# A change to a kernel

A Trainium2 kernel in Tile for eight cores. Each change is traced through the code before it is run; then its result is given, and at the end why.

## The inputs

From the reference program:

~~~python
D_MODEL = 1024
BATCH = 1
SEQ = 256
DEPTH = 2
CTX_LEN = 256
GRID_W = 64
N_MIXERS = 2
FFN_DIM = 2816
N_FOURIER_GROUPS = 4
FOURIER_GROUP_DIM = D_MODEL // N_FOURIER_GROUPS
RET_HEADS = 4
RET_QK_DIM = D_MODEL // RET_HEADS
RET_V_DIM = 2 * D_MODEL // RET_HEADS
RET_QK_TOTAL = RET_HEADS * RET_QK_DIM
RET_V_TOTAL = RET_HEADS * RET_V_DIM
RET_IN_DIM = 2 * RET_QK_TOTAL + 2 * RET_V_TOTAL
RET_CHUNK = 128
ROPE_BASE = 10000.0
N_MOD = 9
NORM_EPS = 1e-6
N_FOURIER_LAYERS = (DEPTH + N_MIXERS - 1) // N_MIXERS
N_RET_LAYERS = DEPTH // N_MIXERS
kernel_name = "hybrid_fourier_retention_prefix_dit"
_drawn_inputs = setup_float32
def setup_float32(seed: int = 0) -> dict:
    key = jax.random.key(0)
    ks = jax.random.split(key, 16)
    f32 = jnp.float32
    base_rate = -np.log(1.0 - 2.0 ** (-5.0 - np.arange(RET_HEADS, dtype=np.float32)))
    base_rate = jnp.asarray(base_rate, dtype=f32)
    return {
        "x": jax.random.normal(ks[0], (BATCH, SEQ, D_MODEL), f32),
        "c": jax.random.normal(ks[1], (BATCH, D_MODEL), f32),
        "ctx": jax.random.normal(ks[2], (BATCH, CTX_LEN, D_MODEL), f32),
        "c_ctx": jax.random.normal(ks[3], (D_MODEL,), f32),
        "ada_w": jax.random.normal(ks[4], (DEPTH, D_MODEL, N_MOD * D_MODEL), f32) * (0.5 * D_MODEL ** -0.5),
        "ada_b": jax.random.normal(ks[5], (DEPTH, N_MOD * D_MODEL), f32) * 0.01,
        "norm_g": 1.0 + 0.02 * jax.random.normal(ks[6], (DEPTH, 3, D_MODEL), f32),
        "final_g": 1.0 + 0.02 * jax.random.normal(ks[7], (D_MODEL,), f32),
        "ffn_w_gate": jax.random.normal(ks[8], (DEPTH, 2, D_MODEL, FFN_DIM), f32) * D_MODEL ** -0.5,
        "ffn_w_up": jax.random.normal(ks[9], (DEPTH, 2, D_MODEL, FFN_DIM), f32) * D_MODEL ** -0.5,
        "ffn_w_down": jax.random.normal(ks[10], (DEPTH, 2, FFN_DIM, D_MODEL), f32) * FFN_DIM ** -0.5,
        "four_w": jax.random.normal(ks[11], (N_FOURIER_LAYERS, D_MODEL, D_MODEL), f32) * D_MODEL ** -0.5,
        "four_b": jax.random.normal(ks[12], (N_FOURIER_LAYERS, D_MODEL), f32) * 0.01,
        "ret_w_in": jax.random.normal(ks[13], (N_RET_LAYERS, D_MODEL, RET_IN_DIM), f32) * D_MODEL ** -0.5,
        "ret_w_out": jax.random.normal(ks[14], (N_RET_LAYERS, RET_V_TOTAL, D_MODEL), f32) * RET_V_TOTAL ** -0.5,
        "ret_decay": base_rate * (1.0 + 0.05 * jax.random.normal(ks[15], (N_RET_LAYERS, 2, RET_HEADS), f32)),
    }
def setup_float32(seed=0):
    import zlib
    import numpy as np
    out = dict(_drawn_inputs(seed))
    spreads = {}
    factors = {'ada_b': 3.777, 'norm_g': 5.184, 'final_g': 7.761, 'four_b': 40.283}
    for name, (base, spread) in spreads.items():
        noise = np.random.default_rng([zlib.crc32(name.encode()), seed]).standard_normal(out[name].shape)
        drawn = base * np.exp(spread * noise) if base else spread * noise
        out[name] = __import__('jax').numpy.asarray(drawn.astype(out[name].dtype))
    for name, factor in factors.items():
        out[name] = (out[name] * factor).astype(out[name].dtype)
    return out
def setup_inputs():
    return {k: jnp.asarray(v).astype(jnp.bfloat16) for k, v in setup_float32(0).items()}
~~~

## The kernel

This version passes the check below. Parts that the changes do not touch are left out, as marked.

~~~python
import math
import numpy as np
import ml_dtypes
import concourse.bass as bass
from concourse import mybir
BF = mybir.dt.bfloat16
F32 = mybir.dt.float32
U16 = mybir.dt.uint16
I32 = mybir.dt.int32
ALU = mybir.AluOpType
ACT = mybir.ActivationFunctionType
AX = mybir.AxisListType
ALLC = ("core_a", "core_b", "hbm")
GROUPS = [list(range(8))]
EPS = 1e-6
RS_WINDOW = 5.0
AG_WINDOW = 1.6
def input_shard_spec():
    return {
        "c": (None, ALLC),
        "c_ctx": (ALLC,),
        "ada_w": (None, ALLC, None),
# ... lines 23 to 46 left out
    def __init__(self, s, t0, n, tag, name):
        self.s, self.t0, self.n, self.tag, self.name = s, t0, n, tag, name
        self.nh = n // 128
        self.pay = n + 2 + 2 * self.nh
def kernel(tc, ins, outs):
    with tc.manual_schedule(
        engines={
            mybir.EngineType.PE,
            mybir.EngineType.DVE,
            mybir.EngineType.Activation,
            mybir.EngineType.SP,
        }
    ):
        emit(tc, ins, outs)
def emit(tc, ins, outs):
# ... lines 62 to 65 left out
    L = Str(0, 0, 256, "0", "lat")
    C = Str(1, 0, 256, "1", "ctx")
    H = [Str(0, 0, 128, "h0", "lat"), Str(0, 128, 128, "h1", "ctx")]
    with (
        tc.sbuf_pool(name="w", bufs=1) as wp,
        tc.sbuf_pool(name="act", bufs=2) as ap_,
        tc.psum_pool(name="pgu", bufs=2) as pgu,
        tc.psum_pool(name="pdn", bufs=2) as pdn,
        tc.psum_pool(name="pm", bufs=2) as pm,
    ):
        NCST = 128 + 2 * 512 + 512
        cst = wp.tile([128, NCST], BF, name="cst")
        rows0 = wp.tile([24, 128], BF, name="rows0")
        rows = wp.tile([32, 128], BF, name="rows")
        cpt = wp.tile([128, 2], BF, name="cpt")
        xn = [wp.tile([128, 2, 1024], BF, name=f"xn{s}", tag=f"xw{s}") for s in range(2)]
        xin = [wp.tile([128, 2, 128], BF, name=f"xin{s}") for s in range(2)]
        wg = [[wp.tile([128, 8, 352], BF, name=f"wg{l}{j}", tag="wg", bufs=2) for j in range(2)] for l in range(2)]
        wu = [[wp.tile([128, 8, 352], BF, name=f"wu{l}{j}", tag="wu", bufs=2) for j in range(2)] for l in range(2)]
        wd = [[wp.tile([128, 3, 1024], BF, name=f"wd{l}{j}", tag="wd", bufs=2) for j in range(2)] for l in range(2)]
        wf = wp.tile([128, 8, 128], BF, name="wf")
        scr = wp.tile([128, 2, 512], F32, tag="xw0", name="scr0")
        scr2 = wp.tile([128, 2, 512], F32, tag="xw1", name="scr2")
        wvo = wp.tile([128, 8, 256], BF, tag="xw0", name="wvo")
        wo = wp.tile([128, 2, 1024], BF, tag="xw1", name="wo")
        dec = wp.tile([128, 2], BF, name="dec")
        ADA = {"0": (0, 0, 2), "A": (0, 2, 5), "B": (0, 5, 9), "C": (1, 0, 9)}
        adk0 = wp.tile([128, 2 * 1024], BF, name="adk0")
        adkA = wp.tile([128, 3 * 1024], BF, tag="wr", name="adkA")
        adkB = wp.tile([128, 4 * 1024], BF, tag="adk", name="adkB")
        adkC = wp.tile([128, 9 * 1024], BF, tag="adk", name="adkC")
        wr = wp.tile([128, 8, 4, 256], BF, tag="wr", name="wr")
# ... lines 98 to 105 left out
        def load(out_ap, in_ap, dep=None):
            i = nc.sync.dma_start(out=out_ap, in_=in_ap)
            if dep is not None:
                tc.add_manual_dep(i.ins, dep.ins.name, sync_dep, reason="load window")
            return i
        Q = []
        def put(us, out_ap, in_ap):
            Q.append((us, out_ap, in_ap))
        def pump(dep, budget):
            while Q and Q[0][0] <= budget:
                us, o_, i_ = Q.pop(0)
                load(o_, i_, dep)
                dep = None
                budget -= us
        def put_ada(g):
            l, m0, m1 = ADA[g]
            for m in range(m0, m1):
                put(0.78, adk[g][:, (m - m0) * 1024 : (m - m0 + 1) * 1024], ins["ada_w"][l][:, m * 1024 : m * 1024 + 1024])
        def put_gu(l, j, which):
            w, name = ((wg, "ffn_w_gate"), (wu, "ffn_w_up"))[which]
            src = ins[name][l, j].rearrange("(k p) f -> p k f", p=128)
            for h in range(2):
                put(1.07, w[l][j][:, 4 * h : 4 * h + 4, :], src[:, 4 * h : 4 * h + 4, :])
        def put_down(l, j):
            src = ins["ffn_w_down"][l, j]
            for k in range(2):
                put(0.78, wd[l][j][:, k, :], src[128 * k : 128 * k + 128, :])
            put(0.59, wd[l][j][0:96, 2, :], src[256:352, :])
        def put_x(s):
            src = ins[("x", "ctx")[s]][0].rearrange("(t p) d -> p t d", p=128)
            for h in range(2):
                put(0.78, xn[s][:, h, :], src[:, h, :])
        rows_zero = wp.tile([128, 1], BF, name="rows_zero")
# ... lines 139 to 144 left out
        dummy = wp.tile([128, 1], BF, name="dummy")
# ... lines 146 to 155 left out
        ones = wp.tile([128, 1], BF, name="ones")
        nc.vector.memset(ones[:], 1.0)
        zero = wp.tile([128, 1], BF, name="zero")
        nc.vector.memset(zero[:], 0.0)
        dif = wp.tile([128, 2, 256], BF, name="dif")
        nc.gpsimd.iota(
            dif[:], [[-128, 2], [1, 256]], base=0, channel_multiplier=-1, allow_small_or_imprecise_dtypes=True
        )
        difT = dif[:].rearrange("p t i -> p (t i)")
        blank = wp.tile([128, 256], BF, name="blank")
        nc.gpsimd.memset(blank[:], 0.0)
        def warm(n):
            ps = pm.tile([128, 256], F32, tag="m", name="ps_warm")
            for _ in range(n):
                nc.tensor.matmul(ps[:], blank[:, 0:128], blank[:], skip_group_check=True)
        st = {}
        rowT = wp.tile([128, 32], F32, name="rowT")
        xT = [wp.tile([128, 256], F32, name=f"xT{s}") for s in range(2)]
        mod = wp.tile([128, 2, 9, 2], F32, name="mod")
        gsc = wp.tile([128, 2, 3, 2], F32, name="gsc")
        shb = wp.tile([128, 2, 3, 2], BF, name="shb")
        def finish_mod(l, m):
            j, kind = divmod(m, 3)
            if kind == 0:
                nc.vector.tensor_copy(shb[:, l, j, :], mod[:, l, m, :])
            elif kind == 1:
                g = rowT[:, 18 + 3 * l + j : 19 + 3 * l + j]
                nc.vector.tensor_scalar(gsc[:, l, j, :], mod[:, l, m, :], 1.0, g, ALU.add, ALU.mult)
            elif j != 1:
                nc.vector.tensor_scalar(mod[:, l, m, :], mod[:, l, m, :], 0.5, None, ALU.mult)
        def ada_matmuls(g, mid=None):
            l, m0, m1 = ADA[g]
            n = m1 - m0
            ps = pm.tile([128, 8, n, 2], F32, tag="m", name="ps_adk")
            for m in range(n):
                for r in range(8):
                    c0 = m * 1024 + r * 128
                    nc.tensor.matmul(ps[:, r, m, :], adk[g][:, c0 : c0 + 128], cps[:])
            if mid is not None:
                mid()
            raw = ap_.tile([128, 8, n * 4], U16, tag="adas", name="adas", bufs=1)
            i = nc.vector.tensor_copy(raw[:].bitcast(F32), ps[:].rearrange("p r m s -> p r (m s)"))
            return raw, i
        def exchange(raw, rec, stream, **pattern):
            with tc.collective(replica_groups=GROUPS, shared_outs=[rec], sems=1, stream=stream) as cc:
                (recv,) = cc.sems
                inc = cc.remote_dma_broadcast_einops(rec, raw, remote_sem=recv, **pattern)
                cc.wait_inc(recv, inc, acquire=[rec])
        GATHER = dict(repeat="R p f -> S p R f")
        A2A = dict(rearrange="R p S f -> S p R f")
        def ada_partial(g, mid=None):
            raw, i = ada_matmuls(g, mid)
            rec = ap_.tile(list(raw.shape), U16, tag="adar", name="adar", bufs=1)
            exchange(raw[:], rec[:], "ada", **A2A)
            return rec
        def ada_finish(g, rec):
            l, m0, m1 = ADA[g]
            n = m1 - m0
            tot = ap_.tile([128, n, 2], F32, tag="adat", name="adat", bufs=1)
            nc.vector.tensor_reduce(
                tot[:].rearrange("p m s -> p (m s)"),
                rec[:].bitcast(F32).rearrange("p r c -> p c r"),
                AX.X,
                ALU.add,
            )
            bias = rowT[:, 9 * l + m0 : 9 * l + m1].unsqueeze(2).to_broadcast([128, n, 2])
            nc.vector.tensor_tensor(mod[:, l, m0:m1, :], tot[:], bias, ALU.add)
            for m in range(m0, m1):
                finish_mod(l, m)
        def ev_tile(S):
            return ap_.tile([128, 8, S.pay], U16, bufs=2 if S.n == 256 else 1, tag=f"every{S.tag}", name="every")
        def broadcast(S, raw):
            e = ev_tile(S)
            exchange(raw[:], e[:], S.name, **GATHER)
            return e[:].bitcast(BF)
        def all_to_all(S, send, dep, w=RS_WINDOW):
            rec = ap_.tile([128, 8, S.n], BF, bufs=1, tag=f"rec{S.tag[-1]}", name="rec")
            exchange(send[:], rec[:], S.name, **A2A)
            pump(dep, w)
            return rec
        class Gather:
            def __init__(self, S, l, j, both=False, split=False):
                self.S, self.split = S, split
                s, x = S.s, xT[S.s][:, S.t0 : S.t0 + S.n]
                self.raw = ap_.tile([128, S.pay], U16, tag=f"pay{S.tag}", name="pay")
                pay = self.raw[:].bitcast(BF)
                self.sq = ap_.tile([128, S.n], BF, tag=f"sq{S.tag}", name="sq")
                nc.vector.tensor_copy(pay[:, S.n : S.n + 2], shb[:, l, j, 0:2] if both else shb[:, l, j, s : s + 1].to_broadcast([128, 2]))
                nc.scalar.activation(out=self.sq[:], in_=x, func=ACT.Square)
                self.dep = nc.vector.tensor_scalar(pay[:, 0 : S.n], x, gsc[:, l, j, s : s + 1], None, ALU.mult)
                if split:
                    self.ev = ap_.tile(
                        [128, 8, S.n + 2], U16, bufs=2 if S.n == 256 else 1, tag=f"every{S.tag}", name="every"
                    )
                    exchange(self.raw[:, 0 : S.n + 2], self.ev[:], S.name, **GATHER)
            def send(self, w):
                S = self.S
                ps = pm.tile([128, S.nh], F32, tag="m", name="ps_ssq")
                for h in range(S.nh):
                    nc.tensor.matmul(ps[:, h : h + 1], self.sq[:, 128 * h : 128 * h + 128], ones[:])
                if self.split:
                    ssq = ap_.tile([128, 2 * S.nh], U16, tag=f"ssq{S.tag}", name="ssq")
                    dep = nc.vector.tensor_scalar(ssq[:].bitcast(F32), ps[:], 128.0 * EPS, None, ALU.add)
                    rec = ap_.tile([128, 8, 2 * S.nh], U16, tag=f"ssr{S.tag}", name="ssr")
                    exchange(ssq[:], rec[:], "ssq" + S.name, **GATHER)
                    st["ssq", S.tag] = rec
                    pump(dep, w)
                    return self.ev[:].bitcast(BF)
                dep = nc.vector.tensor_scalar(
                    self.raw[:, S.n + 2 :].bitcast(F32), ps[:], 128.0 * EPS, None, ALU.add
                )
                e = broadcast(S, self.raw)
                pump(dep, w)
                return e
        def rsqrt_steps(outs_, x, n, tag):
            w = ap_.tile([128, 3, n], F32, tag=f"rs{tag}", name="rs")
            y, t, p = w[:, 0, :], w[:, 1, :], w[:, 2, :]
            def a():
                nc.vector.tensor_scalar(y.bitcast(I32), x.bitcast(I32), -0.5, 1597463007.0, ALU.mult, ALU.add)
            def b():
                if n <= 2:
                    for h in range(n):
                        c = slice(h, h + 1)
                        nc.vector.scalar_tensor_tensor(t[:, c], y[:, c], x[:, c], y[:, c], ALU.mult, ALU.mult)
                else:
                    nc.vector.tensor_tensor(t, y, y, ALU.mult)
                    nc.vector.tensor_tensor(t, t, x, ALU.mult)
            def c():
                nc.vector.scalar_tensor_tensor(p, t, -10.0 / 3.0, t, ALU.add, ALU.mult)
            def d():
                for o_ in outs_:
                    nc.vector.scalar_tensor_tensor(o_, p, 5.0, y, ALU.add, ALU.mult)
            return a, b, c, d
        def rsqrt(outs_, x, n, tag):
            for f in rsqrt_steps(outs_, x, n, tag):
                f()
        def ssq_total(S, ev):
            q = ap_.tile([128, S.nh], F32, tag=f"q{S.tag}", name="q")
            rec = st.pop(("ssq", S.tag), None)
            src = ev[:, :, S.n + 2 :] if rec is None else rec[:]
            src = src.bitcast(F32).rearrange("p r h -> p h r")
            nc.vector.tensor_reduce(q[:], src, AX.X, ALU.add)
            return q
        def inv_rms(S, q, f32=False, bf=True):
            r = ap_.tile([128, S.nh], F32, tag=f"r{S.tag}", name="r") if f32 else None
            rb = ap_.tile([128, S.nh], BF, tag=f"rb{S.tag}", name="rb") if bf else None
            rsqrt([t[:] for t in (rb, r) if t is not None], q[:], S.nh, S.tag)
            return r, rb
        def rms_rows(S, rb):
            rr = ap_.tile([128, S.n + 1], F32, tag=f"rr{S.tag}", bufs=1, name="rr")
            nc.vector.memset(rr[:, S.n : S.n + 1], 1.0)
            ps = pm.tile([128, S.n], F32, tag="m", name="ps_r")
            for h in range(S.nh):
                nc.tensor.matmul(
                    ps[:, 128 * h : 128 * h + 128], rb[:, h : h + 1].to_broadcast([128, 128]), ident
                )
            nc.scalar.copy(rr[:, 0 : S.n], ps[:])
            return rr
        FT = ((0, 128), (128, 128), (256, 96))
        def proj(ps, w, ev, n):
            for k in range(8):
                nc.tensor.matmul(ps, w(k), ev[:, k, 0:n], start=k == 0, stop=k == 7)
        def run(hooks, *key):
            if hooks and key in hooks:
                hooks[key]()
        def ffn_in(S, l, j, ev, hooks=None, rb=None, gates_first=False):
            n = S.n
            a = ap_.tile([128, 3, n], BF, tag=f"a{S.tag}", bufs=1, name="a")
            rr = None
            early = rb is not None
            if rb is None:
                rb = inv_rms(S, ssq_total(S, ev))[1]
            pgs, pus = {}, {}
            def gate(i):
                f0, fn = FT[i]
                pgs[i] = pgu.tile([128, n + 1], F32, tag="g", name="pg")
                proj(pgs[i][0:fn, :], lambda k: wg[l][j][:, k, f0 : f0 + fn], ev, n + 1)
            def up(i):
                f0, fn = FT[i]
                pus[i] = pgu.tile([128, n + 1], F32, tag="u", name="pu")
                proj(pus[i][0:fn, :], lambda k: wu[l][j][:, k, f0 : f0 + fn], ev, n + 1)
            tgs, sgs = {}, {}
            def silu(i):
                fn = FT[i][1]
                tg = ap_.tile([128, n + 1], F32, tag=f"tg{n}", name="tg")
                sgs[i] = ap_.tile([128, n], BF, tag=f"sg{n}", name="sg", bufs=3)
                nc.vector.tensor_tensor(tg[0:fn, :], pgs[i][0:fn, :], rr[0:fn, :], ALU.mult)
                nc.scalar.activation(
                    out=sgs[i][0:fn, :], in_=tg[0:fn, 0:n], func=ACT.Silu, bias=tg[0:fn, n : n + 1]
                )
            for i, (f0, fn) in enumerate(FT):
                if i not in pgs:
                    gate(i)
                if i == 0 and (n == 256 or early):
                    rr = rms_rows(S, rb)
                    if gates_first:
                        gate(1)
                        silu(0)
                        gate(2)
                        silu(1)
                run(hooks, "g", i)
                up(i)
                if i == 0 and not (n == 256 or early):
                    rr = rms_rows(S, rb)
                run(hooks, "m", i)
                if i not in sgs:
                    silu(i)
                run(hooks, "s", i)
                tu = ap_.tile([128, n + 1], F32, tag=f"tu{n}", name="tu")
                nc.vector.tensor_tensor(tu[0:fn, :], pus[i][0:fn, :], rr[0:fn, :], ALU.mult)
                run(hooks, "t", i)
                nc.vector.scalar_tensor_tensor(
                    a[0:fn, i, :], tu[0:fn, 0:n], tu[0:fn, n : n + 1], sgs[i][0:fn, :], ALU.add, ALU.mult
                )
                run(hooks, "a", i)
                if gates_first and i == 0:
                    silu(2)
            return a
        def ffn_out(S, l, j, a, hooks=None):
            n = S.n
            send = ap_.tile([128, 8, n], BF, tag=f"send{S.tag[-1]}", name="send", bufs=1)
            cp = [pdn.tile([128, 2, n], F32, tag="d", name="pd") for q in range(2)]
            cp += [pgu.tile([128, 2, n], F32, tag=t, name="pd") for t in "gu"]
            def mm(q, e, i, order=None):
                d = 2 * q + e
                f0, fn = FT[i]
                nc.tensor.matmul(
                    cp[q][:, e, :],
                    wd[l][j][0:fn, i, 128 * d : 128 * d + 128],
                    a[0:fn, i, :],
                    start=order == 0,
                    stop=order == 1,
                    skip_group_check=True,
                )
            for q in range(3):
                for e in range(2):
                    mm(q, e, 0, 0 if e == 0 else None)
                    mm(q, e, 1)
                if q == 1:
                    run(hooks, "o", 0)
            for q in range(3):
                for e in range(2):
                    mm(q, e, 2, 1 if e else None)
                if q == 1:
                    nc.vector.tensor_copy(send[:, 2:4, :], cp[1][:])
                    run(hooks, "o", 1)
                else:
                    nc.scalar.copy(send[:, 2 * q : 2 * q + 2, :], cp[q][:])
            run(hooks, "o", 2)
            for e in range(2):
                for i in range(3):
                    mm(3, e, i, 0 if e + i == 0 else 1 if e + i == 3 else None)
            dep = nc.scalar.copy(send[:, 6:8, :], cp[3][:])
            run(hooks, "o", 3)
            return send, dep
        def rs(S, l, j, a, hooks=None, w=RS_WINDOW):
            st["rec", S.tag] = all_to_all(S, *ffn_out(S, l, j, a, hooks), w)
        def add_terms(S, l, j):
            t, s = S.tag, S.s
            x = xT[s][:]
            gate = mod[:, l, 6 * j + 2, s : s + 1]
            def a1():
                rec = st["rec", t]
                st["s1", t] = ap_.tile([128, 4, 256], BF, tag=f"s1{t}", name="s1", bufs=1)
                nc.vector.tensor_tensor(st["s1", t][:], rec[:, 0:4, :], rec[:, 4:8, :], ALU.add)
            def a2():
                st["s2", t] = ap_.tile([128, 2, 256], BF, tag=f"s2{t}", name="s2", bufs=1)
                nc.vector.tensor_tensor(st["s2", t][:], st["s1", t][:, 0:2, :], st["s1", t][:, 2:4, :], ALU.add)
            def a3(e):
                nc.vector.scalar_tensor_tensor(x, st["s2", t][:, e, :], gate, x, ALU.mult, ALU.add)
            return a1, a2, lambda: a3(0), lambda: a3(1)
        def gather(S, l, j, both=False, split=False):
            def f():
                st["g", S.tag] = Gather(S, l, j, both, split)
            return f
        def send(S, w=AG_WINDOW):
            def f():
                ev[S.tag] = st["g", S.tag].send(w)
            return f
        def seq(*fs):
            def f():
                for g in fs:
                    g()
            return f
        lg = wp.tile([128, 4], F32, name="lg")
        nlgb = wp.tile([128, 1], F32, name="nlgb")
        masks = wp.tile([128, 4, 256], BF, name="masks")
        mb, me0, me1, me2 = scr[:, 0, :], scr[:, 1, :], scr2[:, 0, :], scr2[:, 1, :]
        def masks_pre0():
            nc.vector.tensor_scalar(lg[:, 2:4], dec[:], -1.0, None, ALU.mult)
            nc.vector.tensor_tensor(lg[:, 0:2], lg[:, 2:4], dec[:], ALU.min)
            nc.vector.tensor_scalar(nlgb[:], lg[:, 1:2], -1.0, None, ALU.mult)
            nc.vector.tensor_scalar(lg[:, 2:4], lg[:, 0:2], 256.0, None, ALU.mult)
        def masks_pre1():
            nc.vector.tensor_scalar(mb, difT, 0.0, lg[:, 1:2], ALU.min, ALU.mult)
            nc.vector.tensor_scalar(me0, difT, 0.0, lg[:, 0:1], ALU.max, ALU.mult)
        def masks_pre2():
            nc.vector.tensor_tensor(me0, me0, mb, ALU.subtract)
        def masks_exp0():
            nc.scalar.activation(out=me0, in_=me0, func=ACT.Exp)
        def masks_exp():
            nc.scalar.activation(out=me1, in_=difT, func=ACT.Exp, scale=lg[:, 0:1], bias=lg[:, 2:3])
            nc.scalar.activation(out=me2, in_=difT, func=ACT.Exp, scale=nlgb[:], bias=lg[:, 3:4])
        def masks_post0():
            for h in range(2):
                blk = me0[:, 256 * h + 128 * h : 256 * h + 128 * h + 128]
                nc.vector.tensor_tensor(blk, blk, ident, ALU.add)
            nc.vector.tensor_scalar(
                masks[:, 0:2, :].rearrange("p h t -> p (h t)"), me0, 1.0 / 16.0, None, ALU.mult
            )
        def masks_post1():
            nc.vector.tensor_tensor(me1, me1, me2, ALU.add)
            nc.vector.tensor_scalar(
                masks[:, 2:4, :].rearrange("p h t -> p (h t)"), me1, 1.0 / 16.0, None, ALU.mult
            )
        cps = wp.tile([128, 2], BF, name="cps")
        nc.scalar.activation(out=cps[:], in_=cpt[:], func=ACT.Silu)
        warm(11)
        raw0, first = ada_matmuls("0")
        rec0 = ap_.tile([128, 8, 8, 8], U16, tag="adar0", name="adar0", bufs=1)
        exchange(raw0[:].rearrange("p r c -> p (r c)"), rec0[:].rearrange("p s r c -> p s (r c)"), "ada", **GATHER)
        put_gu(0, 0, 1)
        put_down(0, 0)
        put_x(1)
        put_ada("A")
        pump(first, 100.0)
        pid = nc.sync.partition_id()
        my = bass.ds(pid * 128, 128)
        for s, n in enumerate(("x", "ctx")):
            load(xin[s][:], ins[n][0].rearrange("(t p) d -> p t d", p=128)[:, :, my])
        load(rows[0:18, :], ins["ada_b"][:, :].rearrange("l (m x) -> (l m) x", m=9)[:, my])
        load(rows[18:24, :], ins["norm_g"][:, :, :].rearrange("l j d -> (l j) d")[:, my])
        load(rows[24:25, :], ins["final_g"][:].unsqueeze(0))
        load(rows[25:26, :], ins["four_b"][:, :])
        put_ada("B")
        pump(None, 100.0)
        put(1.46, wf[:], ins["four_w"][0].rearrange("(k p) e -> p k e", p=128))
        put(0.78, cst[:, 128:1152], table[:, 128:1152])
        put_gu(0, 1, 0)
        last = Q.pop()
        put_ada("C")
        Q.append(last)
        put_gu(0, 1, 1)
        put_down(0, 1)
        put_gu(1, 0, 0)
        put_gu(1, 0, 1)
        put_down(1, 0)
        wri = ins["ret_w_in"][0].rearrange("(k p) f -> p k f", p=128)
        head = pid // 2
        def put_wr(t, c0):
            for h in range(2):
                put(0.78, t[:, 4 * h : 4 * h + 4, :], wri[:, 4 * h : 4 * h + 4, bass.ds(c0, 256)])
# ... lines 508 to 518 left out
        def natural(S):
            s = S.s
            pst = [(pm if s else pdn).tile([128, 4, 256], BF, tag="m" if s else "d", name="ps_x") for _ in range(2)]
# ... lines 522 to 526 left out
            q = ap_.tile([128, 2], F32, tag=f"q{S.tag}", name="q")
            for h in range(2):
                junk = ap_.tile([128, 1024], BF, tag="junk", name="junk", bufs=1)
                nc.scalar.activation(out=junk[:], in_=xn[s][:, h, :], func=ACT.Square, accum_out=q[:, h : h + 1])
            return pst, q
        def natural_r(S, q):
            rb = ap_.tile([128, S.nh], BF, tag=f"rb{S.tag}", name="rb")
            eps = lambda: nc.vector.tensor_scalar(q[:], q[:], 1024.0 * EPS, None, ALU.add)
            return rb, [eps, *rsqrt_steps([rb[:]], q[:], S.nh, S.tag)]
        def first_ev(S, pst, steps):
            e = ev_tile(S)
            eb = e[:].bitcast(BF)
            for k in range(8):
                src, g = pst[k % 2][:, k // 2, :], gf[:, k, S.s : S.s + 1]
                if k % 2:
                    nc.scalar.activation(out=eb[:, k, 0:256], in_=src, func=ACT.Copy, scale=g)
                else:
                    nc.vector.tensor_scalar(eb[:, k, 0:256], src, g, None, ALU.mult)
                if k == 0:
                    nc.vector.tensor_copy(eb[:, :, 256:257], sh0[:, :, S.s : S.s + 1])
                if k % 2 == 0 and steps:
                    steps.pop(0)()
            while steps:
                steps.pop(0)()
            return eb
        ps = pm.tile([128, 24], BF, tag="m", name="ps_rows")
        nc.tensor.transpose(ps[:], rows0[:], cst[0:24, 0:24])
        rowT0 = wp.tile([128, 24], F32, name="rowT0")
# ... lines 555 to 557 left out
        warm(8)
        rb, steps = natural_r(L, q)
        tot0 = wp.tile([128, 8, 2, 2], F32, name="tot0")
        nc.vector.tensor_reduce(
# ... lines 562 to 570 left out
        gf = wp.tile([128, 8, 2], F32, name="gf")
# ... lines 572 to 575 left out
        ev = {"0": first_ev(L, pst, steps)}
        masks_pre0()
        def own_rows():
            ps = pm.tile([128, 32], BF, tag="m", name="ps_rows")
            nc.tensor.transpose(ps[:], rows[:], cst[0:32, 0:32])
            nc.vector.tensor_copy(rowT[:], ps[:])
            nc.vector.tensor_copy(fg[:], rowT[:, 24:25])
            nc.vector.tensor_scalar(rowT[:, 18:24], rowT[:, 18:24], 12.0, None, ALU.mult)
        def own_x(s):
            ps = pm.tile([128, 2, 128], BF, tag="m", name="ps_x")
            for h in range(2):
                nc.tensor.transpose(ps[:, h, :], xin[s][:, h, :], ident)
            nc.scalar.copy(xT[s][:], ps[:].rearrange("p h t -> p (h t)"))
        wcs = wp.tile([128, 8, 2, 128], BF, name="wcs")
        def fold_four():
            for t in range(2):
                for v, tab, pool, tag in ((0, ctab, pm, "m"), (1, stab, pdn, "d")):
                    ps = pool.tile([128, 4, 128], F32, tag=tag, name="ps_w")
                    for b in range(2):
                        nc.tensor.matmul(
                            ps[:], tab[:, b, 128 * t : 128 * t + 128], wf[:, b::2, :], start=b == 0, stop=b == 1
                        )
                    if v == 0:
                        nc.scalar.copy(wcs[:, t::2, 0, :], ps[:])
                    else:
                        nc.vector.tensor_scalar(wcs[:, t::2, 1, :], ps[:], -1.0, None, ALU.mult)
        def ctx_natural():
            st["pst"], st["qc"] = natural(C)
        def ctx_ev():
            st["rbc"], steps = natural_r(C, st["qc"])
            ev["1"] = first_ev(C, st["pst"], steps)
        def ada_part(g, mid=None):
            def f():
                st["ada", g] = ada_partial(g, mid)
            return f
        def four_r(S):
            e = ev[S.tag]
            st["zr", S.tag], _ = inv_rms(S, ssq_total(S, e), f32=True, bf=False)
            sh16 = ap_.tile([128, 8, 1], BF, tag=f"sh16{S.tag}", name="sh16")
            nc.vector.tensor_scalar(sh16[:], e[:, :, 256:257], 16.0, None, ALU.mult)
            st["sh16", S.tag] = sh16
        fgb = wp.tile([128, 128], F32, name="fgb")
        gd = wp.tile([128, 128], BF, name="gd")
        xhl = ap_.tile([128, 2, 256], BF, tag="xhl", name="xhl", bufs=1)
        fg = wp.tile([128, 1], BF, name="fg")
        def final_gain():
            ps = pm.tile([128, 128], F32, tag="m", name="ps_fg")
            nc.tensor.matmul(ps[:], fg[:].to_broadcast([128, 128]), ident)
            nc.scalar.mul(fgb[:], ps[:], 12.0)
        def final_gate():
            nc.vector.tensor_scalar(gd[:], ident, mod[:, 1, 8, 0:1], None, ALU.mult)
        def four_bias(S):
            s = S.s
            bg = ap_.tile([128, 1], F32, tag=f"bg{s}", name="bg")
            nc.vector.tensor_tensor(bg[:], mod[:, 0, 5, s : s + 1], rowT[:, 25:26], ALU.mult)
            nc.vector.tensor_scalar(xT[s][:], xT[s][:], bg[:], None, ALU.add)
        def spread(Y, l, j, l2, j2, extra=None, both=False, w=AG_WINDOW):
            t1, t2, t3, t4 = add_terms(Y, l, j)
            h = {
                ("t", 0): t1,
                ("a", 0): t2,
                ("s", 1): t3,
                ("t", 1): t4,
                ("a", 1): gather(Y, l2, j2, both),
                ("t", 2): send(Y, w),
            }
            for k, (before, fs) in (extra or {}).items():
                h[k] = seq(*fs, h[k]) if before and k in h else seq(h[k], *fs) if k in h else seq(*fs)
            return h
        def finish(g):
            return lambda: ada_finish(g, st["ada", g])
        a = ffn_in(
            L,
            0,
            0,
            ev["0"],
            {
                ("a", 2): seq(masks_pre1, masks_pre2),
            },
            rb=rb,
            gates_first=True,
        )
        rs(
            L,
            0,
            0,
            a,
            {
                ("o", 0): seq(ctx_natural, ctx_ev),
                ("o", 3): seq(ada_part("A"), own_rows, lambda: own_x(0), lambda: own_x(1)),
            },
            w=6.45,
        )
        a = ffn_in(
            C,
            0,
            0,
            ev["1"],
            spread(
                L,
                0,
                0,
                0,
                1,
                {("g", 0): (True, [finish("A")]), ("m", 0): (True, [final_gain]), ("m", 1): (True, [ada_part("B")])},
                w=2.4,
            ),
            rb=st["rbc"],
        )
        rs(
            C,
            0,
            0,
            a,
            {("o", 0): seq(finish("B"), lambda: four_bias(L)), ("o", 3): lambda: four_r(L)},
            w=2.9,
        )
        fold_four()
        def four_z(S):
            s, e = S.s, ev[S.tag]
            z = ap_.tile([128, 2, 256], BF, tag=f"z{s}", bufs=1, name="z")
            r = st["zr", S.tag]
            ps = [pdn.tile([128, 256], F32, tag="d", name="pz") for _ in range(2)]
            for h, ks in ((0, (0, 2, 4, 6)), (1, (0, 2, 4, 6)), (0, (1, 3, 5, 7)), (1, (1, 3, 5, 7))):
                for k in ks:
                    nc.tensor.matmul(
                        ps[h][:],
                        e[:, k, 128 * h : 128 * h + 128],
                        wcs[:, k, :, :].rearrange("p v e -> p (v e)"),
                        start=k == 0,
                        stop=k == 7,
                    )
            for h in range(2):
                nc.scalar.activation(out=z[:, h, :], in_=ps[h][:], func=ACT.Copy, scale=r[:, h : h + 1])
            return z
        def four_y(S, z):
            s, sh16 = S.s, st["sh16", S.tag]
            py = pm.tile([128, 256], F32, tag="m", name="py")
            for h in range(2):
                nc.tensor.matmul(py[:], z[:, h, 0:128], ctab[:, h, :], start=h == 0, stop=False)
                nc.tensor.matmul(py[:], z[:, h, 128:256], stab[:, h, :], start=False, stop=False)
                if h == 0:
                    for k in range(8):
                        nc.tensor.matmul(py[:, 0:1], wcs[:, k, 0, :], sh16[:, k, :], start=False, stop=False)
            nc.tensor.matmul(py[:, 0:1], wcs[:, 0, 0, :], zero[:], start=False, stop=True)
            return py
        def four_add(S, py):
            s = S.s
            nc.vector.scalar_tensor_tensor(xT[s][:], py[:], mod[:, 0, 5, s : s + 1], xT[s][:], ALU.mult, ALU.add)
            gather(S, 0, 2, split=S.s == 0)()
        masks_exp0()
        zl = four_z(L)
        seq(*add_terms(C, 0, 0))()
        gather(C, 0, 1, split=True)()
        py = four_y(L, zl)
        send(C, 0.0)()
        four_add(L, py)
        send(L, 8.0)()
        four_bias(C)
        ada_part("C", lambda: four_r(C))()
        masks_exp()
        zc = four_z(C)
        rb = inv_rms(L, ssq_total(L, ev["0"]))[1]
        nc.scalar.activation(out=dummy[:], in_=rows_zero[:], func=ACT.Silu)
        a = ffn_in(
            L,
            0,
            1,
            ev["0"],
            {("g", 0): lambda: four_add(C, four_y(C, zc)), ("s", 1): send(C, 5.0), ("a", 2): masks_post0},
            rb=rb,
        )
        rs(L, 0, 1, a, {("o", 1): seq(masks_post1, finish("C"))})
        a = ffn_in(C, 0, 1, ev["1"], spread(L, 0, 1, 1, 0))
        rs(C, 0, 1, a)
        wv = wr[:, :, 2, :]
        wsum = wp.tile([128, 8, 2], F32, name="wsum")
        wmean = wp.tile([128, 8], F32, name="wmean")
        def sum_v(k0, k1):
            def f():
                for k in range(k0, k1):
                    for i, w in enumerate((wv, wvo)):
                        junk = ap_.tile([128, 1024], BF, tag="junk", name="junk", bufs=1)
                        nc.scalar.activation(
                            out=junk[:, 0:256], in_=w[:, k, :], func=ACT.Copy, accum_out=wsum[:, k, i : i + 1]
                        )
            return f
        def mean_v():
            nc.vector.tensor_tensor(wmean[:], wsum[:, :, 0], wsum[:, :, 1], ALU.add)
            nc.vector.tensor_scalar(wmean[:], wmean[:], 1.0 / 512.0, None, ALU.mult)
        def centre_v(k0, k1):
            for k in range(k0, k1):
                nc.vector.tensor_scalar(wv[:, k, :], wv[:, k, :], wmean[:, k : k + 1], None, ALU.subtract)
        a = ffn_in(
            L,
            1,
            0,
            ev["0"],
            spread(C, 0, 1, 1, 0, {("s", 0): (False, [sum_v(0, 2)]), ("a", 2): (False, [final_gate, sum_v(2, 3)])}),
        )
        rs(L, 1, 0, a)
        a = ffn_in(
            C,
            1,
            0,
            ev["1"],
            spread(L, 1, 0, 1, 1, {("s", 0): (False, [sum_v(3, 5)]), ("a", 2): (False, [sum_v(5, 6)])}, both=True),
        )
        rs(C, 1, 0, a)
        sum_v(6, 8)()
        def v_row():
            e = ev["0"]
            ps = pm.tile([2, 256], F32, tag="m", name="ps_vb")
            for k in range(8):
                nc.tensor.matmul(ps[:], e[:, k, 256:258], wv[:, k, :], start=k == 0, stop=k == 7)
            row = ap_.tile([2, 256], BF, tag="vbrow", name="vbrow")
            nc.scalar.copy(row[:], ps[:])
            return row
        def v_bias(row):
            both = pm.tile([128, 2, 256], F32, tag="m", name="ps_vbb")
            for s in range(2):
                nc.tensor.matmul(both[:, s, :], ident[0:2, s : s + 1].to_broadcast([2, 128]), row[:])
            vb = ap_.tile([128, 2, 256], F32, tag="vb", bufs=1, name="vb")
            nc.scalar.copy(vb[:], both[:])
            return vb
        def v_matmuls(S, pool, tags):
            e, both = ev[S.tag], []
            for h in range(2):
                ps = pool.tile([128, 256], F32, tag=tags[h], name="ps_v")
                for k in range(8):
                    nc.tensor.matmul(
                        ps[:], e[:, k, 128 * h : 128 * h + 128], wv[:, k, :], start=k == 0, stop=k == 7
                    )
                both.append(ps)
            return both
        def v_evac(v, both, r, vb):
            for h in range(2):
                nc.vector.scalar_tensor_tensor(v[:, h, :], both[h][:], r[:, h : h + 1], vb, ALU.mult, ALU.add)
        def head_proj(S, which):
            both = []
            for half in range(2):
                ps = pgu.tile([128, 257], F32, tag="gu"[half], name="ps_h")
                proj(ps[:], lambda k: wr[:, k, which, 128 * half : 128 * half + 128], ev[S.tag], 257)
                both.append(ps)
            return both
        def scaled(ps, rr, nm):
            t = ap_.tile([128, 257], F32, tag=nm, name="t" + nm)
            nc.vector.tensor_tensor(t[:], ps[:], rr[:], ALU.mult)
            return t
        def biased(ps, rr, nm):
            both = ap_.tile([128, 2, 256], BF, tag=nm, bufs=1, name=nm)
            for i, p in enumerate(ps):
                t = scaled(p, rr, ("tg256", "tu256")[i])
                nc.scalar.activation(out=both[:, i, :], in_=t[:, 0:256], func=ACT.Identity, bias=t[:, 256:257])
            return both
        def rotate(b, nm):
            t1, t2 = b[:, 0, :], b[:, 1, :]
            o_ = ap_.tile([128, 2, 256], BF, tag=nm, bufs=1, name=nm)
            tmp = [ap_.tile([128, 256], BF, tag=f"rot{i}", name=f"rot{i}", bufs=1) for i in range(4)]
            for i, (t, tab) in enumerate(((t1, cosT), (t2, sinT), (t2, cosT), (t1, sinT))):
                nc.vector.tensor_tensor(tmp[i][:], t, tab, ALU.mult)
            nc.vector.tensor_tensor(o_[:, 0, :], tmp[0][:], tmp[1][:], ALU.subtract)
            nc.vector.tensor_tensor(o_[:, 1, :], tmp[2][:], tmp[3][:], ALU.add)
            return o_
        r, rb = inv_rms(L, ssq_total(L, ev["0"]), f32=True)
        pq = head_proj(L, 0)
        rr = rms_rows(L, rb)
        mean_v()
        bq = biased(pq, rr, "bq")
# ... lines 845 to 863 left out
        gl = ap_.tile([128, 2, 256], BF, tag="gl", bufs=1, name="gl")
        for h in range(2):
            t = scaled(pg[h], rr, ("tg256", "tu256")[h])
            nc.scalar.activation(out=gl[:, h, :], in_=t[:, 0:256], func=ACT.Silu, bias=t[:, 256:257])
        rc, rbc = inv_rms(C, ssq_total(C, ev["1"]), f32=True)
        vl = ap_.tile([128, 2, 256], BF, tag="v0", bufs=1, name="v")
        v_evac(vl, pv, r, vb[:, 0, :])
        sT = ap_.tile([128, 4, 256], BF, tag="st", bufs=1, name="st")
        py = [pdn.tile([128, 256], F32, tag="d", name="ps_y") for d in range(2)]
        def scores(kk, s):
            for h in range(2):
                ps = pm.tile([128, 256], F32, tag="m", name="ps_s")
                for d in range(2):
                    nc.tensor.matmul(
                        ps[:], kk[:, d, 128 * h : 128 * h + 128], ql[:, d, :], start=d == 0, stop=d == 1
                    )
                nc.vector.tensor_tensor(sT[:, 2 * s + h, :], ps[:], masks[:, 2 * s + h, :], ALU.mult)
        def y_part(v, s, d):
            for h in range(2):
                nc.tensor.matmul(
                    py[d][:],
                    v[:, h, 128 * d : 128 * d + 128],
                    sT[:, 2 * s + h, :],
                    start=s + h == 0,
                    stop=s + h == 2,
                    skip_group_check=True,
                )
        pk = head_proj(C, 1)
        scores(kl, 0)
        rr = rms_rows(C, rbc)
        kc = biased(pk, rr, "kc")
        pv = v_matmuls(C, pgu, "gu")
        for d in range(2):
            y_part(vl, 0, d)
        vc = ap_.tile([128, 2, 256], BF, tag="v1", bufs=1, name="v")
        v_evac(vc, pv, rc, vb[:, 1, :])
        scores(kc, 1)
        zz = ap_.tile([128, 2, 256], BF, tag="zz", bufs=1, name="zz")
        ysq = ap_.tile([128, 2, 256], BF, tag="ysq", bufs=1, name="ysq")
# ... lines 903 to 907 left out
        def out_proj(t, mid=None):
            T = H[t]
            sendr = ap_.tile([128, 8, 128], BF, tag=f"send{T.tag[-1]}", name="sendr", bufs=1)
            ps = [
                (pgu, pdn)[t].tile([128, 4, 128], F32, tag="d" if t else "gu"[c], name="ps_o") for c in range(2)
            ]
            for d, c in ((0, 0), (0, 1), (1, 0), (1, 1)):
# ... lines 915 to 920 left out
                )
                if d and not c and mid is not None:
                    mid()
            if t == 0:
                nc.vector.tensor_copy(sendr[:, 0:4, :], ps[0][:])
            else:
                nc.scalar.copy(sendr[:, 0:4, :], ps[0][:])
            dep = nc.scalar.copy(sendr[:, 4:8, :], ps[1][:])
            return sendr, dep
        vrec = ap_.tile([128, 8, 4], U16, tag="vrec", name="vrec")
        def stats():
            psv = pm.tile([128, 2], F32, tag="m", name="ps_vs")
            for h in range(2):
                for d in range(2):
                    nc.tensor.matmul(
                        psv[:, h : h + 1], ysq[:, d, 128 * h : 128 * h + 128], ones[:], start=d == 0, stop=d == 1
                    )
            vraw = ap_.tile([128, 4], U16, tag="vraw", name="vraw")
            nc.vector.tensor_scalar(
                vraw[:].bitcast(F32), psv[:], 64.0 / (9.0 * 512.0), 32.0 * EPS / 9.0, ALU.mult, ALU.add
            )
            exchange(vraw[:], vrec[:], "ada", **GATHER)
        s0 = out_proj(0, stats)
        st["rec", "h0"] = all_to_all(H[0], *s0, 0.0)
        s1_ = out_proj(1)
        st["rec", "h1"] = all_to_all(H[1], *s1_)
        vs = ap_.tile([128, 4, 2], F32, tag="vs", name="vs")
        vst = vrec[:].bitcast(F32).rearrange("p (h t) c -> p h t c", t=2)
        nc.vector.tensor_tensor(vs[:], vst[:, :, 0, :], vst[:, :, 1, :], ALU.add)
        vr = ap_.tile([128, 4, 2], F32, tag="vr", name="vr")
        rsqrt([vr[:].rearrange("p h c -> p (h c)")], vs[:].rearrange("p h c -> p (h c)"), 8, "v")
        diag = ap_.tile([128, 2, 4, 128], BF, tag="diag", name="diag", bufs=1)
# ... lines 953 to 956 left out
        for t in range(2):
            rec = st["rec", H[t].tag]
            ps = pm.tile([128, 128], F32, tag="m", name="ps_ro")
            for r_ in range(8):
# ... lines 961 to 969 left out
        def final_send(T):
            rec = st["rec", T.tag]
            ps = pm.tile([128, 128], F32, tag="m", name="ps_f")
            for i in range(2):
                nc.tensor.matmul(ps[:], xhl[:, i, T.t0 : T.t0 + 128], ident, start=i == 0, stop=False)
            for r_ in range(8):
                nc.tensor.matmul(ps[:], rec[:, r_, :], gd[:], start=False, stop=r_ == 7)
            raw = ap_.tile([128, 130], U16, tag=f"payf{T.tag}", name="payf")
            junk = ap_.tile([128, 128], F32, tag="junkf", name="junkf")
            sq = ap_.tile([128, 1], F32, tag=f"sqf{T.tag}", name="sqf")
            nc.scalar.activation(out=junk[:], in_=ps[:], func=ACT.Square, accum_out=sq[:])
            nc.vector.tensor_tensor(raw[:, 0:128].bitcast(BF), ps[:], fgb[:], ALU.mult)
            nc.vector.tensor_scalar(raw[:, 128:130].bitcast(F32), sq[:], 128.0 * EPS, None, ALU.add)
            e = ap_.tile([128, 8, 130], U16, tag=f"evf{T.tag}", name="evf")
            exchange(raw[:], e[:], T.name, **GATHER)
            return e
        def final_out(T, e):
            q = ap_.tile([128, 1], F32, tag=f"q{T.tag}", name="q")
            nc.vector.tensor_reduce(q[:], e[:, :, 128:130].bitcast(F32).rearrange("p r h -> p h r"), AX.X, ALU.add)
            r, _ = inv_rms(T, q, f32=True, bf=False)
            res = ap_.tile([128, 8, 128], BF, tag=f"s1{T.tag[-1]}", name="res", bufs=1)
            eb = e[:].bitcast(BF)
            nc.vector.tensor_scalar(res[:, 0:5], eb[:, 0:5, 0:128], r[:], None, ALU.mult)
            nc.scalar.activation(out=res[:, 5:8], in_=eb[:, 5:8, 0:128], func=ACT.Copy, scale=r[:])
            nc.sync.dma_start(out=out[0, T.t0 : T.t0 + 128, :], in_=res[:].rearrange("p r d -> p (r d)"))
        def prep_h1():
            st["rbh"] = inv_rms(H[1], ssq_total(H[1], ev["h1"]))[1]
        a = ffn_in(H[0], 1, 1, ev["h0"], {("a", 2): prep_h1})
        rs(H[0], 1, 1, a)
        a = ffn_in(H[1], 1, 1, ev["h1"], rb=st["rbh"])
        send1 = ffn_out(H[1], 1, 1, a)
        st["rec", "h1"] = all_to_all(H[1], *send1)
        e0 = final_send(H[0])
        warm(6)
# ... lines 1004 to 1007 left out
~~~

## The check

Each version is built for the chip and then run in the instruction-level simulator with its race detector on. The run must end, and the outputs must be finite and agree with the reference within bounds. A version can fail by a data race, a semaphore race, a deadlock, NaN or inf, wrong values, a read of memory that it has not written, or a refusal by the build. The simulator fills memory that was never written with NaN and refuses most reads of bytes that still belong to an earlier tile. Tile gives a tile its slot at its first write; tiles of one tag take their slots in the order in which the code first writes them, while other ready work may be reordered; a deadlock over slots is found when the kernel is built.

## Change 1, to the kernel above

~~~diff
--- before.py
+++ after.py
@@ -183,16 +183,19 @@
                 nc.vector.tensor_scalar(gsc[:, l, j, :], mod[:, l, m, :], 1.0, g, ALU.add, ALU.mult)
             elif j != 1:
                 nc.vector.tensor_scalar(mod[:, l, m, :], mod[:, l, m, :], 0.5, None, ALU.mult)
-        def ada_matmuls(g, mid=None):
+        def ada_matmuls(g):
             l, m0, m1 = ADA[g]
             n = m1 - m0
-            ps = pm.tile([128, 8, n, 2], F32, tag="m", name="ps_adk")
+            pool, tag = (pgu, "g") if g == "C" else (pm, "m")
+            ps = pool.tile([128, 8, n, 2], F32, tag=tag, name="ps_adk")
             for m in range(n):
                 for r in range(8):
                     c0 = m * 1024 + r * 128
                     nc.tensor.matmul(ps[:, r, m, :], adk[g][:, c0 : c0 + 128], cps[:])
-            if mid is not None:
-                mid()
+            return ps
+        def ada_copy(g, ps):
+            l, m0, m1 = ADA[g]
+            n = m1 - m0
             raw = ap_.tile([128, 8, n * 4], U16, tag="adas", name="adas", bufs=1)
             i = nc.vector.tensor_copy(raw[:].bitcast(F32), ps[:].rearrange("p r m s -> p r (m s)"))
             return raw, i
@@ -203,8 +206,8 @@
                 cc.wait_inc(recv, inc, acquire=[rec])
         GATHER = dict(repeat="R p f -> S p R f")
         A2A = dict(rearrange="R p S f -> S p R f")
-        def ada_partial(g, mid=None):
-            raw, i = ada_matmuls(g, mid)
+        def ada_partial(g, ps=None):
+            raw, i = ada_copy(g, ada_matmuls(g) if ps is None else ps)
             rec = ap_.tile(list(raw.shape), U16, tag="adar", name="adar", bufs=1)
             exchange(raw[:], rec[:], "ada", **A2A)
             return rec
@@ -471,7 +474,7 @@
         cps = wp.tile([128, 2], BF, name="cps")
         nc.scalar.activation(out=cps[:], in_=cpt[:], func=ACT.Silu)
         warm(11)
-        raw0, first = ada_matmuls("0")
+        raw0, first = ada_copy("0", ada_matmuls("0"))
         rec0 = ap_.tile([128, 8, 8, 8], U16, tag="adar0", name="adar0", bufs=1)
         exchange(raw0[:].rearrange("p r c -> p (r c)"), rec0[:].rearrange("p s r c -> p s (r c)"), "ada", **GATHER)
         put_gu(0, 0, 1)
@@ -604,9 +607,9 @@
         def ctx_ev():
             st["rbc"], steps = natural_r(C, st["qc"])
             ev["1"] = first_ev(C, st["pst"], steps)
-        def ada_part(g, mid=None):
+        def ada_part(g, ps=None):
             def f():
-                st["ada", g] = ada_partial(g, mid)
+                st["ada", g] = ada_partial(g, ps)
             return f
         def four_r(S):
             e = ev[S.tag]
@@ -728,11 +731,13 @@
         seq(*add_terms(C, 0, 0))()
         gather(C, 0, 1, split=True)()
         py = four_y(L, zl)
+        psa = ada_matmuls("C")
         send(C, 0.0)()
         four_add(L, py)
+        ada_part("C", psa)()
         send(L, 8.0)()
         four_bias(C)
-        ada_part("C", lambda: four_r(C))()
+        four_r(C)
         masks_exp()
         zc = four_z(C)
         rb = inv_rms(L, ssq_total(L, ev["0"]))[1]
@@ -745,8 +750,10 @@
             {("g", 0): lambda: four_add(C, four_y(C, zc)), ("s", 1): send(C, 5.0), ("a", 2): masks_post0},
             rb=rb,
         )
-        rs(L, 0, 1, a, {("o", 1): seq(masks_post1, finish("C"))})
-        a = ffn_in(C, 0, 1, ev["1"], spread(L, 0, 1, 1, 0))
+        def ctx_rms():
+            st["rbc"] = inv_rms(C, ssq_total(C, ev["1"]))[1]
+        rs(L, 0, 1, a, {("o", 1): seq(ctx_rms, finish("C"))})
+        a = ffn_in(C, 0, 1, ev["1"], spread(L, 0, 1, 1, 0, {("a", 2): (False, [masks_post1])}), rb=st["rbc"])
         rs(C, 0, 1, a)
         wv = wr[:, :, 2, :]
         wsum = wp.tile([128, 8, 2], F32, name="wsum")
~~~

### Trace

1. The diff, in order.
- `ada_matmuls(g)` loses `mid`, returns its PSUM tile, and for `"C"` allocates `[128, 8, 9, 2]` F32 from `pgu` tag `"g"` instead of `pm` tag `"m"`.
- `ada_copy` holds the evacuation into `adas`.
- `ada_partial`/`ada_part` take `ps` instead of `mid`; the `"0"` call is respelled.
- The `"C"` matmuls move before `send(C, 0.0)`; the copy and the "ada" exchange move before `send(L, 8.0)`. `four_r(C)` becomes a plain call.
- `ctx_rms` computes the ctx inverse RMS in hook `("o", 1)` of `rs(L, 0, 1)` and passes it as `rb`. `masks_post1` moves to `("a", 2)` of `ffn_in(C, 0, 1)`.

2. PSUM for `psa`. It takes 8·9·2 = 144 fp32 = 576 bytes, inside a 2 KiB bank. Tag `"g"` already holds `[128, 2, 256]` F32 tiles of 2048 bytes, so no slot grows. The pools take 2·2 + 2 + 2 = 8 banks, as before. Each matmul writes its own two columns `ps[:, r, m, :]` with no accumulation across r or m. The Trainium skill says a `first_mm` clears bits and not data, so a later matmul in the bank leaves earlier columns' values intact.

3. Who held the `"g"` slots? The last user is `cp[2]` in `ffn_out(C, 0, 0)`, read by `nc.scalar.copy(send[:, 2 * q : 2 * q + 2, :], cp[q][:])` earlier in the code. `fold_four` and `four_z` use `pm` and `pdn` only. The next `"g"` tiles are the gates of `ffn_in(L, 0, 1)`; by then `ada_part("C", psa)()` has emitted the only reader of `psa`. Two slots rotate without a cycle.

4. Are all nine pieces of `adkC` emitted before the earlier `ada_matmuls("C")`? Formerly `send(L, 8.0)` with its 8.0 budget came first; now only earlier pumps count. `pump(None, 100.0)` empties the queue. The queue then reads: `wf` 1.46, `cst` 0.78, one half of `put_gu(0, 1, 0)` 1.07, nine pieces of 0.78, the popped `last` 1.07, then `put_gu(0, 1, 1)` and onward.
- `rs(L, 0, 0, w=6.45)`: 6.45 − 1.46 − 0.78 − 1.07 = 3.14. Four pieces leave 2.36, 1.58, 0.80, 0.02. Four are issued.
- `send(L, 2.4)` in the spread: 1.62, 0.84, 0.06. Seven are issued.
- `rs(C, 0, 0, w=2.9)`: 2.12, 1.34 completes nine; `last` leaves 0.27.

Thus every column of `adkC` has its writer ahead of the matmuls in the code, and Tile's read-after-write dependence covers the landing. Lines 508 to 518 are left out; the visible `put` appends behind these entries.

5. The slot of `adkC`. It shares tag `"adk"` (one buffer) with `adkB`, whose last readers are the matmuls of `ada_part("B")` at `("m", 1)` of `ffn_in(C, 0, 0)`. These precede `psa` on PE. The `adkC` DMAs on SP wait for them, and they read `adkB`, loaded far earlier. No wait points forward to `psa`.

6. The `pm` rotation. `py` from `four_y(L, zl)` occupies one slot and `ps_ssq` of `send(C, 0.0)` the other; `four_add(L, py)` frees `py`, and `send(L, 8.0)` takes a slot afterwards. Removing the `"C"` tile from `pm` only loosens this.

7. SBUF buffers of the moved copy and exchange. `adas` has one buffer: its earlier tile for B is released by B's exchange. `adar` has one buffer: B's tile is last read by `finish("B")` at `("o", 0)` of `rs(C, 0, 0)`. Both precede the new place. On DVE the order is now `four_add(L)`, the copy of `psa`, then the ssq evacuation of L; the copy needs only PE work already ahead of it. The "ada" stream order stays 0, A, B, C, stats, identical on all cores. No exchange needs a result that is produced only after itself.

8. `four_r(C)`. It reads `ev["1"]` and pops `("ssq", "1")`, both set by `send(C, 0.0)`, two calls earlier or more. `zc = four_z(C)` reads `st["zr", "1"]` afterwards, as it must. The removed `mid` carried no wait of its own.

9. Does `ctx_rms` see the right gather? `four_add(C, ...)` at `("g", 0)` runs `gather(S, 0, 2, split=S.s == 0)`, hence `split=False`. `send(C, 5.0)` at `("s", 1)` sets `ev["1"]` to the full payload of 256 + 2 + 4 columns. The key `("ssq", "1")` was popped in `four_r(C)`, so `rec is None` and `src = ev[:, :, S.n + 2 :]` is the new sum. Nothing reassigns `ev["1"]` before `ffn_in(C, 0, 1, ev["1"], ...)`. That call's argument `rb=st["rbc"]` is evaluated after `rs(L, 0, 1)` has run the hook. With n = 256, `early` changes nothing in `if i == 0 and (n == 256 or early)`. Tags `q1`, `rs1`, `rb1` have two buffers, and no other allocation of them falls between.

10. Can DVE stall for ever in `ctx_rms`? It waits for the ctx broadcast, started in `ffn_in(L, 0, 1)` from earlier DVE and PE work on every core. On DVE the wait stands before `finish("C")`; the broadcast depends on neither. PE's remaining work for q = 2 and 3 uses `a`, already written. After the hook, the last copies of L's `send` are on ACT. The wait closes.

11. `masks_post1` after the move. The spread has no `("a", 2)` key, so the merge gives `seq(*fs)` and it runs once. It reads `me1`, `me2` in `scr2`, written by `masks_exp()`. `masks[:, 2:4]` is first read at `scores(kc, 1)`, much later. `scr2` shares tag `"xw1"` with `wo`, so the load of `wo` waits longer. Could this block SP against `masks_post1` itself? The place of `wo` in the queue is left out. The weights that `ffn_in(C, 0, 1)` needs end with `put_gu(0, 1, 1)`. After `rs(C, 0, 0)` took `last`, `send(L, 8.0)` issues 2.14 + 2.15 and beyond, so they are ahead of anything queued later.

The rec needed by `add_terms(L, 0, 1)` is exchanged before `pump(dep, w)` in `all_to_all`. The L gather at `("t", 2)` is not read until `ffn_in(L, 1, 0)`. Wherever `wo` stands behind these, its wait ends at `masks_post1`. The slot release counts all accessors of `scr2`, so a `wo` load emitted earlier would still hold back.

12. Values. The same formulas run on the same data; `finish("C")` still precedes the first layer-1 use, the gather `(1, 0)` at `("a", 1)` of `ffn_in(C, 0, 1)`. `four_bias(C)` still precedes `four_add(C)`.

13. Weighing. The riskiest new access is the earlier read of `adkC`; the pump of 2.9 in `rs(C, 0, 0)`, which issues pieces eight and nine, closes it. Next is `scr2` held longer, closed by the SP order of step 11. No fault was found; the forecast is a pass, with residual doubt over the left-out queue lines and collective internals.

Verdict before the run: it passes the check (chance of passing: 88 in 100).

### Result

The version passed the check.

## Why change 1 passed

A near version deadlocked:

~~~text
concourse.bass_interp.DeadlockException: Deadlock detected!
Tile ps_ssq_880 (needed by I-881, InstMatmult from kernel.py::257) is waiting for a slot of tag 'm' of pool 'pm' (bufs=2); all of that tag's slots are held by ps_adk_807, py_793.
If the tiles on a line above must be live at the same time, raise bufs= for their tag or give some of them another tag.
Core 0, ins I-882, InstMatmult from kernel.py::257 deadlocked waiting for instruction I-881, InstMatmult from kernel.py::257 to start in instruction I-882
Core 0, ins I-884, InstTensorScalarPtr from kernel.py::260 deadlocked waiting for instruction I-882, InstMatmult from kernel.py::257 to complete in instruction I-884
[cut]
~~~

From that version to this one:

~~~diff
--- before.py
+++ after.py
@@ -187,5 +187,6 @@
             l, m0, m1 = ADA[g]
             n = m1 - m0
-            ps = pm.tile([128, 8, n, 2], F32, tag="m", name="ps_adk")
+            pool, tag = (pgu, "g") if g == "C" else (pm, "m")
+            ps = pool.tile([128, 8, n, 2], F32, tag=tag, name="ps_adk")
             for m in range(n):
                 for r in range(8):
~~~

The place most exposed is the window where `psa` is alive. `py = four_y(L, zl)` and `psa = ada_matmuls("C")` both come before `send(C, 0.0)()`, and that send needs a PSUM tile of its own, `ps_ssq`, tag `"m"` of `pm` with two slots. `py` is freed only by `four_add(L, py)`, and `psa` only by the copy in `ada_part("C", psa)()`; both stand after the send.

The line that keeps it right is `pool, tag = (pgu, "g") if g == "C" else (pm, "m")`. It moves `psa` out of `pm`, so `ps_ssq` gets the second slot.

The near version has `tag="m"` there. Its message says `ps_ssq_880` waits for a slot of tag `'m'` while `ps_adk_807` and `py_793` hold both. I-884, an InstTensorScalarPtr, waits for the matmul I-882, which waits for I-881. Lines 257 and 260 of the message are, by count in the printed code, the `ps_ssq` matmul and the ssq `tensor_scalar` of the split branch in `send`, so I-884 is that `tensor_scalar`; the readers that would free the slots are emitted on DVE after it.

The rule is slot lifetime, from the message and the statement of the check: tiles of one tag take slots in first-write order. In the kernel before the change, `four_add(L, py)` came ahead of the `"C"` matmuls, so `py` was already released.

On a chip. No chip run of this version is shown, and a pass in the simulator leaves that open.

The trace in hindsight. The forecast was right. Steps 2, 3 and 6 decided it: `psa` fits a `"g"` slot, `"g"` is free there, and `pm` then holds only `py` and `ps_ssq`. Step 6 is true but understates the point: at the new place the tile in `pm` would make three live tiles for two slots, which taking it out of `pm` avoids. Step 13 ranks the earlier read of `adkC` as the riskiest access and does not mention tag `"m"`; the near version's deadlock shows that the choice of pool for `psa` is what the pass turns on. Step 4's budgets recount: four, then seven, then nine pieces, 0.27 left. Step 11 leans on left-out lines for the place of `wo`; the pass settles that doubt for the build and simulator.

To carry over. When matmuls move ahead of the evacuation of an earlier PSUM tile, count the tiles of that tag live at the next allocation against `bufs`, and check whether their releasing reads come later on an engine that the waiting tile also blocks.
